# A change to a kernel

A Trainium2 kernel in raw Bass. Each change is traced through the code before it is run; then its result is given, and at the end why.

## The inputs

From the reference program:

~~~python
D_MODEL = 2048
BATCH = 1
SEQ = 256
DEPTH = 1
CHUNK = 64
EPS = 1e-6
S5_GROUPS = 32
S5_GROUP_DIM = 16
S5_WIDTH = S5_GROUPS * S5_GROUP_DIM
S5_STATE = 64
S5_DT_MIN = 1e-3
S5_DT_MAX = 1e-1
HG_HEADS = 6
HG_DK = 128
HG_DV = 128
HG_KEY_WIDTH = HG_HEADS * HG_DK
HG_WIDTH = HG_HEADS * HG_DV
ML_HEADS = 4
ML_DH = 192
ML_WIDTH = ML_HEADS * ML_DH
ML_CONV = 4
MIX_WIDTH = S5_WIDTH + HG_WIDTH + ML_WIDTH
N_BRANCH = 3
FFN_DIM = 5632
FFN_CONV = 3
IN_WIDTHS = (S5_WIDTH,
             HG_KEY_WIDTH, HG_KEY_WIDTH,
             HG_WIDTH, HG_WIDTH,
             ML_WIDTH, ML_WIDTH, ML_WIDTH,
             ML_HEADS, ML_HEADS,
             N_BRANCH * D_MODEL)
IN_TOTAL = 12040
_first_inputs = first_inputs
_narrow_inputs = first_inputs
MLA_HEADS = 8
Q_LORA = 512
KV_LORA = 512
QK_NOPE = 128
QK_ROPE = 64
V_DIM = 128
ROPE_THETA = 10000.0
Q_BLOCK = 128
DIL_HEADS = 8
DIL_DIM = 128
DIL_PATTERNS = ((128, 1), (512, 4), (2048, 16))
DIL_BLOCK = 64
N_BRANCH_2 = 2
def setup_inputs(seed=0):
    out = dict(first_inputs(seed))
    for name, value in second_inputs(seed + 1).items():
        if name != "x":
            out[name + "_2"] = value
    return out
def setup_inputs(seed=0):
    import zlib
    import numpy as np
    out = dict(_drawn_inputs(seed))
    spreads = {}
    factors = {'g_mix_2': 8.0,
     'b_gate_2': 8.0,
     'g_cq_2': 8.0,
     'w_uq_2': 8.0,
     'g_ckv_2': 8.0,
     'w_ukv_2': 6.286,
     'g_q_nope_2': 8.0,
     'g_q_rope_2': 8.0,
     'g_k_nope_2': 8.0,
     'g_k_rope_2': 8.0,
     'g_q_dil_2': 64.0,
     'g_k_dil_2': 64.0,
     'w_o_mla_2': 6.285,
     'g_ffn_2': 29.765}
    for name, (base, spread) in spreads.items():
        noise = np.random.default_rng([zlib.crc32(name.encode()), seed]).standard_normal(out[name].shape)
        drawn = base * np.exp(spread * noise) if base else spread * noise
        out[name] = __import__('jax').numpy.asarray(drawn.astype(out[name].dtype))
    for name, factor in factors.items():
        out[name] = (out[name] * factor).astype(out[name].dtype)
    return out
~~~

## The kernel

This version passes the check below. Parts that the changes do not touch are left out, as marked.

~~~python
from contextlib import ExitStack
import numpy as np
import concourse.bass as bass
from concourse import mybir
F32 = mybir.dt.float32
R32 = mybir.dt.float32r
I32 = mybir.dt.int32
ALU = mybir.AluOpType
ACT = mybir.ActivationFunctionType
AX = mybir.AxisListType
P = 128
T = 256
TB = T // P
D = 2048
KT = D // P
EPS = 1e-6
RING = 4
UNIT = KT * P
AHEAD = 2
S5_TILES = 4
S5_STATES = 16
S5_STEPS = 8
S5_SIDE = 16
S5_ROWS = 32
HG = 6
ML = 4
ML_DH = 192
ML_TILES = 6
FF = 5632
# ... lines 30 to 35 stand in the diff
SLOPES = [2.0 ** -(h + 1) for h in range(HEADS)]
MASKED = -1e30
TWO_PI = 2 * np.pi
PI_HI, PI_MID = 6.28125, 0.0019350051879882812
PI_LO = TWO_PI - PI_HI - PI_MID
ROUND = 1.5 * 2 ** 23
PI_IN = 3.1415925
VEC = [("mix_norm", 16), ("final_norm", 16), ("ffn_norm", 16), ("g_mix", 16), ("g_ffn", 16),
       ("b_gate", 32), ("ffn_conv", 4 * 88), ("ml_conv", 5 * 6), ("s5_d", 4), ("b_glu", 4), ("hg_lb", 6),
       ("hg_norm", 6), ("ml_norm", 6), ("g_cq", 4), ("g_ckv", 4), ("g_q_nope", 1), ("g_k_nope", 1),
       ("g_q_rope", 2), ("g_k_rope", 2), ("g_q_dil", 1), ("g_k_dil", 1), ("lam_re", 16), ("lam_im", 16),
       ("log_dt", 16), ("b_ig", 1), ("b_fg", 1)]
VAT, _n = {}, 0
for _name, _w in VEC:
    VAT[_name] = _n
    _n += _w
VCOLS = _n
U0, CX0, F0, O0, Q0, OG0 = 0, 4, 10, 16, 22, 28
M_TILES = 34
PIECES = []
for _h in range(ML):
    _j = 3 * (_h // 2)
    PIECES.append([(_j, 0, 128, 0), (_j + 1, 0, 64, 128)] if _h % 2 == 0
                  else [(_j + 1, 64, 128, 0), (_j + 2, 0, 128, 64)])
HEAD_ORDER = [8, 9, 10, 0, 11, 1, 12, 2, 13, 3, 14, 4, 15, 5, 6, 7]
IN2, GATES2, TOKENS2 = 26, 32, 8
GATES, HALF = 48, UNIT // 2
GATES_FED = 46
def gate_of(c):
    if c < KT:
        return (0 if c < 4 else 1), c
    return (2, c - 2 * KT) if c >= 2 * KT else ((1 if c < 20 else 0), c - KT)
def gate_tile(c):
    for first, last, at in ((0, 20, 62), (20, 38, 28), (38, 46, 82), (46, 48, 90)):
        if first <= c < last:
            return at + c - first
GATE_TILE = {gate_of(c): gate_tile(c) for c in range(GATES)}
WHOLE2 = 3
SPLIT2 = IN2 + GATES2 + TOKENS2
class Count:
    def __init__(self, sem):
        self.sem, self.base, self.i, self.per, self.k = sem, 0, None, 0, 0
    def add(self, n=1):
        self.k += n
    def value(self):
        if self.i is None or self.per == 0:
            return self.base + self.k
        return self.i * self.per + (self.base + self.k)
    def enter(self, i, per):
        self.base, self.k, self.i, self.per = self.base + self.k, 0, i, per
    def leave(self, rounds):
        assert self.k == self.per, (self.k, self.per)
        self.base, self.k, self.i, self.per = self.base + self.per * rounds, 0, None, 0
class Units:
    def __init__(self, landed, rounded, lowered, consumed, drained):
        self.pos = 0
        self.landed, self.rounded, self.lowered, self.consumed, self.drained = (
            [Count(s) for s in sems] for sems in (landed, rounded, lowered, consumed, drained))
    def next(self, drained=True, split=False):
        s = self.pos % RING
        self.pos += 1
        self.landed[s].add(16)
        before, free = self.consumed[s].value(), self.drained[s].value()
        self.consumed[s].add()
        if split:
            self.rounded[s].add()
            self.lowered[s].add()
        if drained:
            self.drained[s].add()
        return s, self.landed[s].value(), before, self.consumed[s].value(), free
    def enter(self, i, turns=1, drained=1, split=0):
        self.turns = turns
        for counts, per in ((self.landed, 16), (self.rounded, split), (self.lowered, split),
                            (self.consumed, 1), (self.drained, drained)):
            for c in counts:
                c.enter(i, per * turns)
    def leave(self, n):
        self.pos += (n - 1) * self.turns * RING
        for c in self.landed + self.rounded + self.lowered + self.consumed + self.drained:
            c.leave(n)
    def skip(self, n, drained=True, split=False):
        for _ in range(n):
            self.next(drained, split)
    def align(self, slot):
        while self.pos % RING != slot:
            self.pos += 1
    def token_flags(self, odd):
        return [(q < 2) == odd for q in range(RING)]
    def token_banks(self, odd):
        return [(self.pos + q) % RING for q, kept in enumerate(self.token_flags(odd)) if kept]
    def skip_tokens(self, groups, first=False):
        for g in range(groups):
            for kept in self.token_flags((g % 2 == 1) != first):
                self.next(kept, True)
    def all_drained(self):
        return [(c.sem, c.value()) for c in self.drained]
def build(nc, t, out):
    with ExitStack() as ctx:
        def sb(name, shape, dt=F32):
            return ctx.enter_context(nc.sbuf_tensor(name, shape, dt))
        def alias(name, base, shape, at=0, more=0):
# ... lines 137 to 145 stand in the diff
        w_if = sb("w_if", [P, KT, 32 + ML])
        ones = sb("ones", [P, P])
        acol = sb("acol", [P, TB, ML])
        lb = sb("lb", [P, 4, HG])
        s5c = sb("s5c", [P, 16, S5_STATES])
        s5p = sb("s5p", [P, S5_STEPS, 2, S5_STATES])
        small = sb("small", [P, 2, 8])
        xms = sb("xms", [P, T])
        xrs = sb("xrs", [P, T])
        xtmp = sb("xtmp", [P, T])
        sb("arena_pad", [P, -nc.sbuf_base % 128 // 4])
        ARENA = nc.sbuf_bytes_remaining // 4 // 16 * 16
        arena = sb("arena", [P, ARENA])
        arena_base = nc.sbuf_base - ARENA * 4
        def tiles(at, n):
            assert at + n * T <= ARENA, (at + n * T, ARENA)
            return arena[:, at:at + n * T].rearrange("p (k t) -> p k t", t=T)
# ... lines 163 to 170 stand in the diff
               for k in range(n)]
        in2_high, in2_low = [x[:, 0] for x in in2], [x[:, 1] for x in in2]
        out_both = alias("out_both", arena_base, [P, 2, KT, T], 46)
        out_high, out_low = out_both[:, 0], out_both[:, 1]
        y_high, y_low = alias("y_high", arena_base, [P, 12, T], 4), alias("y_low", arena_base, [P, M_TILES, T], 0)
        u_high = alias("u_high", arena_base, [P, S5_TILES, T], 127)
# ... lines 177 to 188 stand in the diff
        W = 94 * T
        CONV, CA, QH, KH = tiles(78 * T, 6), MT[:, CX0:CX0 + 6], tiles(W + 6 * T, 6), tiles(W + 12 * T, 6)
        rows = arena[0:ML, W + 18 * T:W + 24 * T].rearrange("p (k t) -> p k t", t=T)
        MB, TH = tiles(W + 24 * T, 4), tiles(W + 28 * T, 4)
        PM = arena[:, W:W + 6 * T].rearrange("p (h c) -> p h c", h=ML)
        HH, MSQ = CA, QH
        HK, HPR, HX1 = tiles(W, 6), tiles(W + 6 * T, 6), tiles(W + 12 * T, 6)
        HX0, HF, HQ = MT[:, CX0:CX0 + 6], MT[:, F0:F0 + 6], MT[:, Q0:Q0 + 6]
        PD = tiles(W + 18 * T, 6)
        PO = arena[:, W + 24 * T:W + 27 * T].rearrange("p (h c) -> p h c", h=HG)
        hmask = arena[:, W + 33 * T:W + 37 * T].bitcast(I32).rearrange("p (l c) -> p l c", l=8)
        HO, HSQ = HX1, HX0
        SR, SI = tiles(W, 4), tiles(W + 4 * T, 4)
        turns = [(tiles(82 * T, 4), tiles(86 * T, 4))] + [(tiles(W + 16 * T, 4), tiles(W + 20 * T, 4))] * 3
        tmp_r, tmp_i = tiles(W + 24 * T, 4), tiles(W + 28 * T, 4)
        GA = tiles(W + 33 * T, 4)
        s5_b, s5_c = arena[:, 12 * T:16 * T], arena[:, W + 12 * T:W + 16 * T]
# ... lines 206 to 212 stand in the diff
        in2_rs = arena[:, 44 * T:45 * T]
        P2 = tiles(8 * T, 26)
        VD = arena[:, 34 * T:42 * T].rearrange("p (b h c) -> p b h c", b=TB, c=P)
        G2 = tiles(46 * T, GATES2)
        out_sum = tiles(62 * T, KT)
        QN, QR, KN = tiles(0, 8), tiles(127 * T, 4), tiles(78 * T, 8)
        VM = arena[:, 86 * T:94 * T].rearrange("p (b h c) -> p b h c", b=TB, c=P)
        SQE, MSE, RSE = tiles(78 * T, 8), tiles(86 * T, 1), tiles(87 * T, 1)
        SQ, MS, RS = tiles(94 * T, 8), tiles(102 * T, 8), tiles(110 * T, 8)
        band = tiles(118 * T, 6)
        CQ, CKV, KR = P2[:, 0:4], P2[:, 4:8], P2[:, 8:10]
        QD, KD = P2[:, 10:18], P2[:, 18:26]
        OA = P2[:, 0:8]
        ES = [SQ[:, 0:2], SQ[:, 2:4]]
        PS = [SQ[:, 4:6], SQ[:, 6:8]]
        BS = [RS[:, 4:6], RS[:, 6:8]]
        bank = [ctx.enter_context(nc.psum_tensor(f"bank{i}", [P, 2, T], F32)) for i in range(4)]
        late = ctx.enter_context(nc.psum_tensor("late", [P, 4, 2, T], F32))
        bank += [late[:, i] for i in range(4)]
        bank_row = [b[:].rearrange("p a t -> p (a t)") for b in bank]
        def sem(name):
            return ctx.enter_context(nc.semaphore(name))
        landed = [sem(f"unit_landed{s}") for s in range(RING)]
        rounded = [sem(f"unit_rounded{s}") for s in range(RING)]
        lowered = [sem(f"unit_lowered{s}") for s in range(RING)]
        consumed = [sem(f"unit_consumed{s}") for s in range(RING)]
        drained = [sem(f"bank_drained{s}") for s in range(RING)]
        x_landed = [sem(f"x_landed{g}") for g in range(4)]
        gain_landed, vec_landed, cst_landed = sem("mix_norm_landed"), sem("vec_landed"), sem("cst_landed")
        start_rounded, start_lowered = sem("start_rounded"), sem("start_lowered")
        start_squared, start_summed = sem("start_squared"), sem("start_squares_summed")
        factor_turned, mix_done, h_normed = sem("token_factor_turned"), sem("mix_function_done"), sem("h_normalised")
        hmask_landed, band_landed, x_stored = sem("hmask_landed"), sem("band_landed"), sem("x_stored")
        ones_set = sem("ones_set")
        dve_chain, act_chain = sem("dve_chain"), sem("act_chain")
        norm_squared, norm_summed = sem("norm_squared"), sem("norm_summed")
        norm_mean, norm_rooted, norm_done = sem("norm_mean"), sem("norm_rooted"), sem("norm_done")
        norm_rows, norm_spread = sem("norm_rows_ready"), sem("norm_rows_spread")
        conv_ready, conv_act, qk_ready = sem("ml_conv_ready"), sem("ml_conv_act"), sem("ml_qk_ready")
        if_summed, rows_abs, rows_log, rows_ready, rows_thr = (sem("ml_if_summed"), sem("ml_rows_abs"),
                                                               sem("ml_rows_log"), sem("ml_rows_ready"),
                                                               sem("ml_rows_threshold"))
        cast_done, cast_taken = sem("ml_broadcast_done"), sem("ml_broadcast_taken")
        ml_scored, ml_arg, ml_exp, ml_p = sem("ml_scored"), sem("ml_arg"), sem("ml_exp"), sem("ml_p")
        ml_den_taken = sem("ml_den_taken")
        ml_den, ml_rden, ml_num, ml_h = sem("ml_den"), sem("ml_rden"), sem("ml_num"), sem("ml_h")
        ml_done = sem("ml_done")
        hg_x, hg_scored, hg_taken, hg_out, hg_kept = (sem("hg_x"), sem("hg_scored"), sem("hg_taken"),
                                                      sem("hg_out"), sem("hg_kept"))
        hg_done = sem("hg_done")
        lb_arg, lb_exp = sem("hg_bound_arg"), sem("hg_bound_exp")
        s5_arg, s5_fn = sem("s5_arg"), sem("s5_function")
        s5_fed, s5_in, s5_states = sem("s5_fed"), sem("s5_input_turned"), sem("s5_states")
        s5_c_made = sem("s5_output_matrix_made")
        s5_pre, s5_gelu = sem("s5_pre"), sem("s5_gelu")
        s5_gate, s5_done = sem("s5_gate"), sem("s5_done")
        s5_b_landed, s5_c_landed, s5_out = sem("s5_b_landed"), sem("s5_c_landed"), sem("s5_out")
        h_rounded, h_lowered = sem("h_rounded"), sem("h_lowered")
        half_landed = [sem(f"half_landed{s}") for s in range(RING)]
        half_rounded = [sem(f"half_rounded{s}") for s in range(RING)]
        half_lowered = [sem(f"half_lowered{s}") for s in range(RING)]
        half_consumed = [sem(f"half_consumed{s}") for s in range(RING)]
        silu_pair, ff_done, conv_made = sem("silu_pair"), sem("ff_act_done"), sem("ff_conv_made")
        half_copied = sem("ff_low_half_copied")
        x_normed, gains_made = sem("x_normalised"), sem("mix2_gains_made")
        raw_squared2, raw_summed2 = sem("raw_squared_with_gain"), sem("raw_squares_with_gain_summed")
        merged_rounded, merged_lowered = sem("merged_rounded"), sem("merged_lowered")
        y_rounded, y_lowered = sem("y_rounded"), sem("y_lowered")
        y2_rounded, y2_lowered = sem("y2_rounded"), sem("y2_lowered")
        raw_rounded, raw_lowered = sem("raw_rounded"), sem("raw_lowered")
        raw_squared, raw_summed = sem("raw_squared"), sem("raw_squares_summed")
        acts_rounded, acts_lowered = sem("acts_rounded"), sem("acts_lowered")
        last_acts_lowered = sem("last_acts_lowered")
        down_drained = [sem(f"down_drained{b}") for b in range(2)]
        at_scored, at_max, at_exp, at_p = sem("at_scored"), sem("at_max"), sem("at_exp"), sem("at_p")
        at_turned, at_pt, at_out, at_kept = sem("at_turned"), sem("at_pt"), sem("at_out"), sem("at_kept")
        at_bias = sem("at_bias")
        in2_made, gate2_summed, gate2_done = sem("in2_made"), sem("gate2_summed"), sem("gate2_done")
        key_turned = sem("key_rope_turned")
        block = ctx.enter_context(nc.Block())
# ... lines 293 to 332 left out
        def _(sp):
# ... lines 334 to 366 left out
            def load_half(src, cols=HALF, after=None):
# ... lines 368 to 374 left out
            def load_gate(c):
                m, n = gate_of(c)
                for half in range(2):
                    load_half(t["w_gates"][KT * m + n][:, half * HALF:(half + 1) * HALF])
# ... lines 379 to 395 left out
            for half in range(2):
                load_half(t["w_glu"][0][:, half * HALF:(half + 1) * HALF])
# ... lines 398 to 436 left out
        def _(pe):
            units = Units(landed, rounded, lowered, consumed, drained)
            down_free = [Count(s) for s in down_drained]
            for c in down_free:
                c.base = 1
# ... lines 442 to 580 left out
            def down(m):
                pe.wait_ge(acts_lowered, SPLIT_UP * (m + 1))
                with pe.Fori(0, 8) as i:
# ... lines 584 to 586 left out
                    for b in range(2):
                        pe.wait_ge(down_drained[b], down_free[b].value())
                        down_free[b].add()
                        for q in range(4):
                            s, _, _, _, _ = units.next(False, split=True)
                            pe.wait_ge(lowered[s], units.lowered[s].value())
                            for k in range(DOWN):
# ... lines 594 to 596 left out
                                if n == FF_TILES - 2:
                                    pe.wait_ge(last_acts_lowered, 2 * m + 2)
                                c = slice(k * P, (k + 1) * P)
                                mm(bank[4 + b][:], w_high[:, s, c], acts_both[:, :, n], n == 0, False)
                                last = mm(bank[4 + b][:, 1], w_low[:, s, c], acts_high[:, n], False, n == FF_TILES - 1)
# ... lines 602 to 636 left out
            def gate():
# ... lines 638 to 641 left out
                for half in range(2):
                    s, _, _, _, _ = halves.next(half == 1, True)
                    pe.wait_ge(half_rounded[s], halves.rounded[s].value())
                    for j in range(KT // 2):
                        k, c = KT // 2 * half + j, slice(j * P, (j + 1) * P)
                        mm(bank[at][:, 0], half_high[:, s, c], h_high[:, k], k == 0, False)
                        mm(bank[at][:, 0], half_high[:, s, c], h_low[:, k], False, False)
# ... lines 649 to 959 left out
        def _(act):
# ... lines 961 to 1141 left out
            def round_gate():
                for half in range(2):
                    s, there, _, _, _ = halves_ahead.next(False, split=True)
                    act.wait_ge(half_landed[s], there)
                    A(half_high[:, s], half_raw[:, s], ACT.Copy).then_inc(half_rounded[s], 1)
# ... lines 1147 to 1233 left out
            def round_act(n):
                A(acts_high[:, bass.ds(n, 1)], ACTS[:, bass.ds(n, 1)], ACT.Copy).then_inc(acts_rounded, 1)
# ... lines 1236 to 1268 left out
            def feed_forward():
# ... lines 1270 to 1274 left out
                last = FF_TILES - 2
                pair_round(21, [UNIT] * 2 + [DOWN * P] * 2, (False, False))
                act.wait_ge(consumed[(units.pos - 1) % RING], units.consumed[(units.pos - 1) % RING].value())
                A(acts_high[:, SPLIT_UP:last], ACTS[:, SPLIT_UP:last], ACT.Copy).then_inc(acts_rounded, 1)
                act.wait_ge(ff_done, acts.value())
                A(acts_high[:, last:], ACTS[:, last:], ACT.Copy).then_inc(acts_rounded, 1)
# ... lines 1281 to 1400 left out
        def _(dve):
# ... lines 1402 to 1613 left out
            def lower_gate():
                for half in range(2):
                    s, _, _, _, _ = half_units.next(False, split=True)
                    dve.wait_ge(half_rounded[s], half_units.rounded[s].value())
                    tt(half_low[:, s], half_raw[:, s], half_high[:, s].bitcast(F32), SUB).then_inc(half_lowered[s], 1)
# ... lines 1619 to 1642 left out
            def s5_turn(f, part):
# ... lines 1644 to 1649 left out
                c4, s4, t4 = (x.rearrange("p n (a b) -> p n a b", b=S5_SIDE) for x in (*turns[f], tiles((4 if f else 74) * T, 4)))
# ... lines 1651 to 1820 left out
            def merge(pair, third, high, low, split):
                base = merges[0]
# ... lines 1823 to 1825 left out
                def lower_merged(n):
                    dve.wait_ge(merged_rounded, KT * base + n + 1)
# ... lines 1828 to 1933 left out
            def gate_pair(n):
                a, b = GATE_TILE[0, n], GATE_TILE[1, n]
                return tiles(a * T, b - a + 1)[:, ::b - a]
# ... lines 1937 to 1971 left out
            def pair_round(i, cols, made, first=False):
                for j in range(2):
# ... lines 1974 to 1982 left out
                    tt(ACTS[:, bass.ds(i * 2 + j, 1)], cv[:, 2 * j:2 * j + 1], cv[:, 2 * j + 1:2 * j + 2])\
                        .then_inc(ff_done, 1)
            def feed_forward(made, links):
# ... lines 1986 to 2002 left out
                for part in (slice(SPLIT_UP, FF_TILES - 2), slice(FF_TILES - 2, FF_TILES)):
                    acts.add()
                    dve.wait_ge(acts_rounded, acts.value())
                    tt(acts_low[:, part], ACTS[:, part], acts_high[:, part].bitcast(F32), SUB)\
# ... lines 2007 to 2010 left out
            base = units.pos
# ... lines 2012 to 2090 left out
            def lower_ahead(u):
                while ahead.pos - base < min(SPLIT2, u + AHEAD + 1):
# ... lines 2093 to 2206 left out
        def _(pool):
# ... lines 2208 to 2210 left out
            def lower_acts():
                with pool.Fori(0, SPLIT_UP) as i:
# ... lines 2213 to 2216 left out
                    lower(acts_low[:, c], ACTS[:, c], acts_high[:, c]).then_inc(acts_lowered, 1)
# ... lines 2218 to 2246 left out
def host_layout(g):
    a = {}
    w = g["w_in"][0]
    at = np.cumsum([0, 512, 768, 768, 768, 768, 768, 768, 768, 4, 4])
# ... lines 2251 to 2277 left out
    swap = np.stack([np.arange(FF_TILES), FF_TILES + np.arange(FF_TILES)], axis=1).ravel()
# ... lines 2279 to 2303 left out
    taps = np.concatenate([g["ffn_conv_w"][0], g["ffn_conv_b"]], axis=0).reshape(4, 2 * FF_TILES, P)
# ... lines 2305 to 2356 left out
~~~

## The check

Each version is built for the chip and then run in the instruction-level simulator with its race detector on. The run must end, and the outputs must be finite and agree with the reference within bounds. A version can fail by a data race, a semaphore race, a deadlock, NaN or inf, wrong values, a read of memory that it has not written, or a refusal by the build. The simulator fills memory that was never written with NaN and refuses most reads of bytes that still belong to an earlier tile. The race detector takes semaphore waits and drains, with what follows from them, as order. Queue order serves between TensorE's matmuls and transposes, except in the row-tile case below; on another engine it does not order a compute instruction's write after an earlier compute instruction's read, whatever the distance. It also counts as data races, when nothing orders them, two engines on one PSUM bank and 32-partition quadrant, reads included; two matmuls from different row tiles of one tiling mode into one bank and quadrant; and two Pool instructions in which different Q7 cores both read or both write the same 16 partitions, the cores being counted from each operand's start partition. A wait on an engine's compute instruction covers its earlier compute instructions. Most reads of SBUF or PSUM bytes last written under another tensor's name are refused, padding included.

## Change 1, to the kernel above

~~~diff
--- before.py
+++ after.py
@@ -30,6 +30,7 @@
 FF_TILES = FF // P
 DOWN = FF_TILES // 4
 W_SHIFT = 960
+IN2_SHIFT, UP_SHIFT, ACTS_SHIFT = 32, 80, 64
 LATE = 12
 SPLIT_UP = 34
 HEADS = 8
@@ -137,9 +138,11 @@
             return nc.alloc_sbuf_tensor_at(name, shape, R32, offset=base + at * T * 4 + more)
         ring = sb("ring", [P, RING, UNIT])
         ring_base = nc.sbuf_base - RING * UNIT * 4
+        sb("ring_pad", [P, 32])
         xT = sb("xT", [P, KT, T])
         hT = sb("hT", [P, KT, T])
         hT_base = nc.sbuf_base - KT * T * 4
+        sb("hT_pad", [P, 32])
         vec = sb("vec", [P, VCOLS])
         cst = sb("cst", [P, 3, P])
         pick = sb("pick", [P, 3, 2 * HEADS - 1])
@@ -163,8 +166,8 @@
         w_low = alias("w_low", ring_base, [P, RING, UNIT])
         w_high = alias("w_high", arena_base, [P, RING, UNIT], 94, W_SHIFT)
         mix_high, mix_low = (alias(f"mix_{n}", arena_base, [P, KT, T], a) for n, a in (("high", 46), ("low", 62)))
-        in2_early = alias("in2_early", hT_base, [P, 8, 2, T])
-        in2_mid = alias("in2_mid", arena_base, [P, 3, 2, T], 88)
+        in2_early = alias("in2_early", hT_base, [P, 8, 2, T], 0, IN2_SHIFT)
+        in2_mid = alias("in2_mid", arena_base, [P, 3, 2, T], 88, ACTS_SHIFT)
         in2_next = alias("in2_next", arena_base, [P, 1, 2, T], 127)
         in2_late = alias("in2_late", arena_base, [P, KT - LATE, 2, T], 0)
         in2 = [part[:, k] for part, n in ((in2_early, 8), (in2_mid, 3), (in2_next, 1), (in2_late, KT - LATE))
@@ -177,12 +180,14 @@
         h_high, h_low = alias("h_high", arena_base, [P, KT, T], 46), alias("h_low", hT_base, [P, KT, T])
         half_raw = ring[:, 0:2].rearrange("p s (q c) -> p (s q) c", c=HALF)
         half_low = alias("half_low", ring_base, [P, RING, HALF])
-        half_high = alias("half_high", ring_base, [P, RING, HALF], 2 * UNIT // T)
+        half_high = alias("half_high", ring_base, [P, RING, HALF], 2 * UNIT // T, 64)
         y2_all, y2_band = alias("y2_all", arena_base, [P, HEADS, T], 0), alias("y2_band", arena_base, [P, HEADS, T], 26)
         y2_low = alias("y2_low", arena_base, [P, 26, T], 0)
-        up_early, up_late = alias("up_early", hT_base, [P, 8, 2, T]), alias("up_late", arena_base, [P, 8, 2, T], 78)
+        up_early, up_late = (alias(name, base, [P, 16 * T + 8], at, UP_SHIFT - 16)[:, 4:4 + 16 * T]
+                             .rearrange("p (k a t) -> p k a t", a=2, t=T)
+                             for name, base, at in (("up_early", hT_base, 0), ("up_late", arena_base, 78)))
         ups = [part[:, k] for part in (up_early, up_late) for k in range(8)]
-        acts_both = alias("acts_both", arena_base, [P, 2, FF_TILES, T], 0)
+        acts_both = alias("acts_both", arena_base, [P, 2, FF_TILES, T], 0, ACTS_SHIFT)
         acts_low, acts_high = acts_both[:, 0], acts_both[:, 1]
         MT = tiles(0, M_TILES)
         VN = arena[:, 34 * T:46 * T].rearrange("p (b h c) -> p b h c", b=TB, c=P)
@@ -206,7 +211,7 @@
         c_re, c_im, c_new, c_tmp = (arena[:, a * T:(a + 2) * T].rearrange("p (n c) -> p n c", c=S5_ROWS)
                                     for a in (106, 108, 102, 104))
         powers = arena[:, 90 * T:94 * T].rearrange("p (j n a) -> p j n a", j=4, a=S5_SIDE)
-        ACTS = tiles(0, FF_TILES)
+        ACTS = tiles(ACTS_SHIFT // 4, FF_TILES)
         cv = tiles(127 * T, 4)
         sum2, square2 = arena[:, 129 * T:130 * T], arena[:, 130 * T:131 * T]
         final_rs, mix2_rs = arena[:, 42 * T:43 * T], arena[:, 43 * T:44 * T]
~~~

### Trace

1. Hunks in order.
- Constants `IN2_SHIFT=32`, `UP_SHIFT=80`, `ACTS_SHIFT=64` (bytes).
- `ring_pad` and `hT_pad`, each 32 words (128 B), placed after `ring` and `hT`.
- `in2_early` moves +32 B over `hT`. `in2_mid` moves +64 B at arena tile 88.
- `half_high` moves +64 B in the upper half of `ring`.
- `up_early` and `up_late` become a [P, 4104] tensor at +64 B, viewed from word 4, so the data starts at +80 B.
- `acts_both` moves +64 B at tile 0. `ACTS` becomes `tiles(16, 44)`.
- No semaphore, wait or PSUM bank is touched.

2. Do the bases still name the right bytes? `ring_base = nc.sbuf_base - RING * UNIT * 4` is computed before `ring_pad`, and `hT_base` before `hT_pad`. Both pads therefore lie directly after their buffers and the bases are right.

3. Space, in bytes per partition. ring 32768 + 128, xT 16384, hT 16384 + 128 make 65792. VCOLS is 80+32+352+30+4+4+6+6+6+4+4+1+1+2+2+1+1+48+2 = 586 words, 2344 B, giving 68136. cst 1536, pick 180, w_if 2304, ones 512, acol 32, lb 96, s5c 1024, s5p 1024, small 64, and three [P, T] at 3072 give 77980. The highest printed arena use is `tiles(127 * T, 4)`, ending at 131 tiles, 134144 B. The sum is 212124. The Trainium skill's SBUF page gives about 208 KiB usable. About 700 B remain; the arena pad takes at most 124, rounding of `vec` and `pick` a few tens, and `// 16 * 16` at most 60. `assert at + n * T <= ARENA` holds with some hundreds of bytes to spare.

4. Arena alignment: the pads add 256 B, twice 128, so `-nc.sbuf_base % 128` is unchanged and `arena_pad` keeps its size.

5. `half_high`: start 16 × 1024 + 64 = 16448, length 4 × 4096 = 16384, end 32832. `ring` ends at 32768 and the pad at 32896, so it stays out of `xT`. `half_raw` and `half_low` occupy 0 to 16384. Slot 3 is 28736 to 32832, which includes 64 B of padding. Those bytes are written by `A(half_high[:, s], half_raw[:, s], ACT.Copy)` and read by PE under the same name after `half_rounded[s]`; nothing unwritten is read.

6. Does the slide of `half_high` cross unit slots? Half 1 is 20544 to 24640, formerly ending at 24576. It now touches the first 64 B of ring slot 3. Entering the half phase, ACT's write of half 1 needs PE done with `w_low` slot 3; leaving it, a DMA to slot 3 needs half 1 consumed. `round_gate` itself waits only on `half_landed[s]`, and the hand-over in `load_half` and around it is left out. Inside the half phase no unit data is there. This is open only at the two transitions.

7. `in2_early`: 32 + 16384 = 16416, under 16512 (hT plus pad). Its k-th pair now straddles old pairs of `h_low` and `up_early`. The view is still [P, 8, 2, T], so `part[:, k]` is unchanged.

8. `up_early`: the tensor starts at 64, length (4096+8) × 4 = 16416, end 16480, under 16512. The data is 80 to 16464. The `(k a t)` view with a=2, t=256 gives k=8, and `part[:, k]` still gives [P, 2, T]. The start of 80 B is a multiple of 4; an fp32 operand has to start at a multiple of its element size, so the operand is legal.

9. `up_late`: data 78T+80 to 94T+80 (T as a 1024 B tile). `w_high` starts at 94T+960, so rounding of the up weights in flight does not meet it.

10. Early activation rounding against `up_late`: `round_act(n)` writes `acts_high[n]` while up matmuls still run. acts_high starts at 44T+64. n=0 is 44T+64 to 45T+64, n=17 is 61T+64 to 62T+64, and n=33 (SPLIT_UP-1) ends at 78T+64. Data of `up_late` begins at 78T+80. Is a byte shared? No, 16 B lie between. n=34 to 43 would overlap `up_late`, but ACT first waits `consumed[(units.pos - 1) % RING]`, the last up unit, before `A(acts_high[:, SPLIT_UP:last], ...)`; matmuls complete in order, so earlier up reads are done too.

11. In-place lowering: `ACTS` starts at word 16 = 64 B, exactly where `acts_low` starts. `tt(acts_low[:, part], ACTS[:, part], acts_high...)` still reads and writes the same addresses elementwise. ACTS[43] ends at 44T+64, where acts_high[0] begins, so an ACTS write does not hit a rounded tile. Pool's `lower(acts_low[:, c], ...)` pairs likewise.

12. The end of `acts_high`: 88T+64. If `in2_mid` is made while `down` still reads acts (its first twelve tiles avoid the acts region), it must start no lower. It starts at 88T+64. `in2_mid` ends at 94T+64, below 94T+960. `in2_next` at 127 is untouched, and `w_high` ends at 126T+960.

13. `final_rs` (42T) and `mix2_rs` (43T) formerly matched tiles 42 and 43 of acts; each now also meets the tail of the preceding tile. `in2_rs` (44T) now meets the last 64 B of acts_low[43]. Can one be written before the last down matmul reads it? By their names these are normalisation factors, which need every down output; `last` of the final down output is in order behind all earlier reads on PE. The producing lines are left out, but an earlier tile's read adds nothing to a wait that covers a later one. For `in2_rs` the neighbour is the last tile, which a factor from the complete sum still follows.

14. `in2_late` stays at 0 to 8T. It lay under acts_low before; now it also covers bytes 0 to 64, which the shifted acts do not use. It is written in full under its own name before use.

15. `SQ = tiles(94 * T, 8)` now shares 64 B with `in2_mid`'s last low tile. SQ already overlaps `w_high` slot 0 (94T+960 onward), and `VM` at 86T to 94T overlaps `in2_mid`. Whether the first SQ write waits for the last in2 unit, and not slot 0 alone, is in lines left out. Printed code shows no early SQ write.

16. Names: are any bytes read under a name that did not write them? `ACTS` is written and read as arena; `acts_*`, `ups`, `in2` and `half_high` are each written under the new placement before use. The four skipped words on either side of the up views are neither written nor read.

17. Weighing. No printed line shows a fault. The shifts fit one another: 64 below 80, acts end equal to in2_mid start, pads large enough, ACTS moved with acts_low. The riskiest new accesses are half 1 of `half_high` in ring slot 3 and the `in2_mid` tail at tile 94, both possible races only at hidden transitions. For `up_late`, the riskiest visible neighbour, the closing line is `up_late`'s start at 78T+80 against acts_high[33] ending at 78T+64. The forecast is a pass, with a data race as the alternative.

Verdict before the run: it passes the check (chance of passing: 77 in 100).

### Result

The version passed the check. It also gave the right result on a Trainium2 chip.

## Why change 1 passed

A near version failed with a data race:

~~~text
RaceCondition: Single-core race (core 0)
WRITE(acts_both_70) without proper synchronization with prior op READ(up_late_69) which is PE instruction #8091, but this WRITE is only synchronized with PE instructions through #8073.
Prior Instruction I-5843 :  PE Matmult out=[dt.float32@bank3_set:[[512, 128], [1, 256]]] in=[dt.float32r@up_late_69_set+4:[[4104, 128], [1, 256]], dt.float32r@w_low_49_set+7168:[[8192, 128], [1, 128]]] start_tensor_calc=False stop_tensor_calc=False tile_size=(128, 128) tile_position=(0, 0) 
[cut]
~~~

From that version to this one:

~~~diff
--- before.py
+++ after.py
@@ -31,5 +31,5 @@
 DOWN = FF_TILES // 4
 W_SHIFT = 960
-IN2_SHIFT, UP_SHIFT, ACTS_SHIFT = 32, 48, 64
+IN2_SHIFT, UP_SHIFT, ACTS_SHIFT = 32, 80, 64
 LATE = 12
 SPLIT_UP = 34
~~~

The deciding place is between `acts_high` and `up_late`. `round_act(n)` rounds activations during the up-projection. Write T for one tile of 1024 B. `acts_both` starts at byte 64, so `acts_high[n]` covers (44+n)T+64 to (45+n)T+64. The last early tile, n=33, ends at 78T+64.

With `UP_SHIFT` 80, the `up_late` tensor starts at 78T+64 and its data, from word 4, at 78T+80. The early writes therefore miss both the tensor and its data. From n=34 on the tiles do overlap `up_late`, but the printed `act.wait_ge(consumed[...])` stands before `A(acts_high[:, SPLIT_UP:last], ...)`.

The near version had `UP_SHIFT` 48, which put the data at 78T+48. Its first 16 B, four words, lay inside `acts_high[33]`. Its message names a write of `acts_both_70` against a PE read of `up_late_69` from element +4, the first data word. The write is synchronised only through PE #8073, while the read is #8091. The write's own operand is cut, so n=33 is the likely tile.

The code gives the byte ranges. The check gives the rule that an unordered write to bytes still being read is a race. The fix is by address: no wait was added.

The trace in hindsight. The forecast was right. Step 10 decided it: it set 78T+64, the end of `acts_high[33]`, against 78T+80, the start of the `up_late` data, which is the pair in the near version's message. Step 1 supplied the start of both up tensors and of their data (step 8 worked out the extent of `up_early` only), and step 17 named the line.

The space sum of step 3 recounts to 212124 B, about 700 B under about 212,800.

Steps 6, 13 and 15 rested on left-out lines, and step 16 in part. Step 10 took the unit in the printed `consumed` wait to be the last up unit, with the unit order left out. The simulator pass settles these for the checker; the chip run gave a right result but does not by itself prove every order.

To carry over. When aliased buffers are shifted by a few bytes, compare in bytes the end of the last tile written early with the first byte of the neighbour still being read, and let only the tiles beyond that point depend on the later wait.
